# A change to a kernel

A Trainium2 kernel in Tile. Each change is traced through the code before it is run; then its result is given, and at the end why.

## The inputs

From the reference program:

~~~python
D_MODEL = 1024
BATCH = 1
SEQ = 4096
DEPTH = 1
D_MIX = D_MODEL
ATT_HEADS = 8
ATT_HEAD_DIM = 64
ATT_WIDTH = ATT_HEADS * ATT_HEAD_DIM
KV_LATENT = 128
IDX_HEADS = 8
IDX_DIM = 32
TOPK_MAX = 256
Q_BLOCK = 128
SSM_WIDTH = D_MIX - ATT_WIDTH
GROUP_CH = 16
N_GROUPS = SSM_WIDTH // GROUP_CH
STATE = 64
DT_MIN = 0.001
DT_MAX = 0.1
LN_EPS = 1e-5
RMS_EPS = 1e-6
DEEPNORM_ALPHA = (2 * DEPTH) ** 0.25
DEEPNORM_BETA = (8 * DEPTH) ** -0.25
SPLITS = (ATT_WIDTH, KV_LATENT, IDX_HEADS * IDX_DIM, IDX_DIM, IDX_HEADS, ATT_WIDTH, SSM_WIDTH, SSM_WIDTH)
D_IN = sum(SPLITS)
kernel_name = 'hymba_dsa_s5_deepnorm_trunk'
_drawn_inputs = setup_inputs
def setup_inputs(seed: int = 0) -> dict:
    key = jax.random.key(seed)
    ks = jax.random.split(key, 19)
    f = jnp.float32
    L = DEPTH
    nrm = jax.random.normal
    x = nrm(ks[0], (BATCH, SEQ, D_MODEL), f)
    w_in = nrm(ks[1], (L, D_MODEL, D_IN), f) * (D_MODEL ** -0.5)
    kv_norm_g = 1.0 + 0.1 * nrm(ks[2], (L, KV_LATENT), f)
    w_uk = nrm(ks[3], (L, ATT_HEADS, KV_LATENT, ATT_HEAD_DIM), f) * (KV_LATENT ** -0.5)
    w_uv = nrm(ks[4], (L, ATT_HEADS, KV_LATENT, ATT_HEAD_DIM), f) * (KV_LATENT ** -0.5) * DEEPNORM_BETA
    log_dt = jax.random.uniform(ks[5], (L, N_GROUPS), f, minval=math.log(DT_MIN), maxval=math.log(DT_MAX))
    n = jnp.arange(STATE, dtype=f)
    a_re = -0.5 + 0.01 * nrm(ks[6], (L, N_GROUPS, STATE), f)
    a_im = jnp.pi * n + 0.01 * nrm(ks[7], (L, N_GROUPS, STATE), f)
    b_re = nrm(ks[8], (L, N_GROUPS, STATE, GROUP_CH), f) * ((2 * GROUP_CH) ** -0.5)
    b_im = nrm(ks[9], (L, N_GROUPS, STATE, GROUP_CH), f) * ((2 * GROUP_CH) ** -0.5)
    c_re = nrm(ks[10], (L, N_GROUPS, GROUP_CH, STATE), f) * ((2 * STATE) ** -0.5)
    c_im = nrm(ks[11], (L, N_GROUPS, GROUP_CH, STATE), f) * ((2 * STATE) ** -0.5)
    d_skip = nrm(ks[12], (L, N_GROUPS, GROUP_CH), f)
    w_glu = nrm(ks[13], (L, SSM_WIDTH, 2 * SSM_WIDTH), f) * (SSM_WIDTH ** -0.5)
    b_glu = 0.01 * nrm(ks[14], (L, 2 * SSM_WIDTH), f)
    w_out = nrm(ks[15], (L, D_MIX, D_MODEL), f) * (D_MIX ** -0.5) * DEEPNORM_BETA
    ln_g = 1.0 + 0.1 * nrm(ks[16], (L, D_MODEL), f)
    ln_b = 0.01 * nrm(ks[17], (L, D_MODEL), f)
    return {'x': x, 'w_in': w_in, 'kv_norm_g': kv_norm_g, 'w_uk': w_uk, 'w_uv': w_uv,
            'log_dt': log_dt, 'a_re': a_re, 'a_im': a_im, 'b_re': b_re, 'b_im': b_im,
            'c_re': c_re, 'c_im': c_im, 'd_skip': d_skip, 'w_glu': w_glu, 'b_glu': b_glu,
            'w_out': w_out, 'ln_g': ln_g, 'ln_b': ln_b}
def setup_inputs(seed=0):
    import zlib
    import numpy as np
    out = dict(_drawn_inputs(seed))
    spreads = {}
    factors = {'kv_norm_g': 8.0,
     'w_uk': 3.473,
     'w_uv': 2.896,
     'log_dt': 64.0,
     'a_re': 64.0,
     'a_im': 64.0,
     'b_re': 64.0,
     'b_im': 64.0,
     'c_re': 64.0,
     'c_im': 64.0,
     'b_glu': 64.0,
     'ln_b': 5.794}
    for name, (base, spread) in spreads.items():
        noise = np.random.default_rng([zlib.crc32(name.encode()), seed]).standard_normal(out[name].shape)
        drawn = base * np.exp(spread * noise) if base else spread * noise
        out[name] = __import__('jax').numpy.asarray(drawn.astype(out[name].dtype))
    for name, factor in factors.items():
        out[name] = (out[name] * factor).astype(out[name].dtype)
    return out
~~~

## The kernel

This version passes the check below. Parts that the changes do not touch are left out, as marked.

~~~python
import math
from contextlib import ExitStack
import concourse.bass as bass
import concourse.tile as tile
from concourse import mybir
from concourse._compat import with_exitstack
from concourse.masks import make_identity
import concourse._compat as _compat
def _quiet(name, *args, **kwargs):
    pass
_compat.warn_once_per_call_stack = _quiet
_compat.log.warn_once_per_call_stack = _quiet
bass.log.warn_once_per_call_stack = _quiet
FT = mybir.dt.float32
FR = mybir.dt.float32r
BF = mybir.dt.bfloat16
I32 = mybir.dt.int32
AF = mybir.ActivationFunctionType
OP = mybir.AluOpType
AX = mybir.AxisListType
PSUM = bass.MemoryType.PSUM
DRAM = bass.MemoryType.DRAM
P = 128
S = 4096
D = 1024
KD = D // P
NT = S // P
C = 512
NCH = S // C
HEADS = 8
HD = 64
NSEL = 256
G = 32
GC = 16
ST = 64
L = 8
NK = S // L
BIG = 2.0 ** 100
OUTSIDE = -2.0 ** 90
SPARE = -2.0 ** 95
TIE = 2.0 ** -120
TOP = 3.0e38
ROUNDS = 10
AIM = NSEL - 4.5
ALPHA = 2.0 ** 0.25
LN_EPS = 1e-5
RMS_EPS = 1e-6
OFF_Q, OFF_CKV, OFF_QI, OFF_KW, OFF_GA, OFF_U, OFF_GS = 0, 512, 640, 896, 936, 1448, 1960
def ft(ap):
    return ap.bitcast(FT)
# ... lines 51 to 56 left out
):
    nc = tc.nc
    PE, DVE, ACT, POOL, SP = nc.tensor, nc.vector, nc.scalar, nc.gpsimd, nc.sync
    consts = ctx.enter_context(tc.tile_pool(name="consts", bufs=1))
    dram = ctx.enter_context(tc.tile_pool(name="dram", bufs=1, space=DRAM))
    def split(hi, lo, src, scale=1.0):
        ACT.activation(hi, src, AF.Copy, scale=scale)
        if scale == 1.0:
            DVE.tensor_tensor(lo, src, ft(hi), op=OP.subtract)
        else:
            DVE.scalar_tensor_tensor(lo, src, scale, ft(hi), op0=OP.mult, op1=OP.subtract)
    def mm3(ps, lh, ll, rh, rl, first, last):
        PE.matmul(ps, lh, rh, start=first, stop=False)
        PE.matmul(ps, lh, rl, start=False, stop=False)
        PE.matmul(ps, ll, rh, start=False, stop=last)
    ident = consts.tile([P, P], FT, name="ident")
    make_identity(nc, ident)
    ones = consts.tile([P, P], FT, name="ones")
    DVE.memset(ones, 1.0)
    capm = consts.tile([P, P], FT, name="capm")
    DVE.memset(capm, TOP)
    POOL.affine_select(out=capm, in_=capm, pattern=[[-1, P]], compare_op=OP.is_ge, fill=OUTSIDE, base=0,
                       channel_multiplier=1)
    kvg = consts.tile([P, 1], FT, name="kvg")
    SP.dma_start(kvg, kv_g[0].rearrange("(p o) -> p o", o=1))
    epsr = consts.tile([P, 1], FT, name="epsr")
    DVE.memset(epsr, RMS_EPS)
    bigc = consts.tile([P, 1], FT, name="bigc")
    DVE.memset(bigc, BIG)
    epsl = consts.tile([P, 1], FT, name="epsl")
    DVE.memset(epsl, LN_EPS)
    qT_d = dram.tile([512, S], FT, name="qT_d")
    ga_d = dram.tile([512, S], FT, name="ga_d")
    gs_d = dram.tile([512, S], FT, name="gs_d")
    u_d = dram.tile([512, L, NK], FT, name="u_d")
    y_d = dram.tile([512, L, NK], FT, name="y_d")
    c_d = dram.tile([P, S], FT, name="c_d")
    w_d = dram.tile([20, P, 2, KD, P], FT, name="w_d")
    qs_d = dram.tile([NT // 2, P, HEADS, 2 * P], FT, name="qs_d")
    mask_d = dram.tile([S, S], BF, name="mask_d")
    v_d = dram.tile([HEADS, P, NT, P], FT, name="v_d")
    k_d = dram.tile([HEADS, P, S], FT, name="k_d")
    o_d = dram.tile([HEADS, P, S], FT, name="o_d")
    den = consts.tile([P, NT, HEADS], FT, name="den")
    w_v = w_in[0].rearrange("(k p) e -> p k e", p=P)
    x_v = x[0].rearrange("(a p) d -> p a d", p=P)
    COLS = ([("kw", 0, OFF_KW), ("qi", 0, OFF_QI), ("qi", 1, OFF_QI + P), ("ckv", 0, OFF_CKV)]
            + [("u", j, OFF_U + P * j) for j in range(4)] + [("q", j, OFF_Q + P * j) for j in range(4)]
            + [("ga", j, OFF_GA + P * j) for j in range(4)] + [("gs", j, OFF_GS + P * j) for j in range(4)])
    GROUPS = [[2, 3]] + [list(range(4 * c, 4 * c + 4)) for c in range(1, 4)] + [[i, i + 1] for i in range(16, NT, 2)]
    ENG = {}
# ... lines 108 to 112 left out
    one = idxs.enter_context(tc.tile_pool(name="i_one", bufs=1))
    wk = idxs.enter_context(tc.tile_pool(name="i_wk", bufs=2))
    psi = idxs.enter_context(tc.tile_pool(name="i_ps", bufs=2, space=PSUM))
    kst = one.tile([P, S], FR, name="kst")
    wi = one.tile([P, NT, HEADS], FT, name="wi")
    tieb = one.tile([P, S], BF, name="tieb")
    POOL.iota(tieb, pattern=[[1, S]], base=0, channel_multiplier=0, allow_small_or_imprecise_dtypes=True)
    DVE.tensor_scalar(tieb, tieb, -TIE, None, op0=OP.mult)
    slot = one.tile([P, 8], FT, name="slot")
    POOL.iota(slot, pattern=[[1, 8]], base=0, channel_multiplier=0, allow_small_or_imprecise_dtypes=True)
    spare = one.tile([P, 8], FT, name="spare")
    DVE.memset(spare, SPARE)
    neg1 = one.tile([P, 4], FT, name="neg1")
    DVE.memset(neg1, -1.0)
    zc = one.tile([P, NT], FT, name="zc")
    gc = one.tile([P, NT], FT, name="gc")
    ic = one.tile([P, NT], FT, name="ic")
    tcol = one.tile([P, NT], FT, name="tcol")
    ucol = one.tile([P, NT], FT, name="ucol")
    fl = one.tile([P, NT], FT, name="fl")
    sdl = one.tile([P, NT], FT, name="sdl")
# ... lines 134 to 139 left out
    with ExitStack() as ph:
        pz = ph.enter_context(tc.tile_pool(name="z0", bufs=1))
        def zt(name):
            return pz.tile([P, NT], FT, name=name)
        n_, p_, q_, t_, a_, m_ = (zt(f"z{k}") for k in range(6))
        POOL.iota(n_, pattern=[[P, NT]], base=1, channel_multiplier=1, allow_small_or_imprecise_dtypes=True)
        DVE.tensor_scalar(n_, n_, float(NSEL + 1), None, op0=OP.max)
        DVE.reciprocal(p_, n_)
        DVE.tensor_scalar(p_, p_, AIM, None, op0=OP.mult)
        DVE.tensor_scalar(q_, p_, -1.0, 1.0, op0=OP.mult, op1=OP.add)
        DVE.tensor_tensor(q_, p_, q_, op=OP.min)
        ACT.activation(t_, q_, AF.Ln)
        ACT.activation(t_, t_, AF.Sqrt, scale=-2.0)
        DVE.tensor_scalar(q_, t_, 0.04481, 0.99229, op0=OP.mult, op1=OP.add)
        DVE.tensor_tensor(q_, q_, t_, op=OP.mult)
        DVE.tensor_scalar(q_, q_, 1.0, None, op0=OP.add)
        DVE.reciprocal(q_, q_)
        DVE.tensor_scalar(a_, t_, 0.27061, 2.30753, op0=OP.mult, op1=OP.add)
        DVE.tensor_tensor(a_, a_, q_, op=OP.mult)
        DVE.tensor_tensor(zc, t_, a_, op=OP.subtract)
        DVE.tensor_scalar(m_, p_, 0.5, -2.0, op0=OP.is_gt, op1=OP.mult)
        DVE.tensor_scalar(m_, m_, 1.0, None, op0=OP.add)
        DVE.tensor_tensor(zc, zc, m_, op=OP.mult)
        DVE.tensor_tensor(a_, zc, zc, op=OP.mult)
        ACT.activation(a_, a_, AF.Exp, scale=-0.5)
        DVE.scalar_tensor_tensor(ic, a_, 1.0 / math.sqrt(2 * math.pi), n_, op0=OP.mult, op1=OP.mult)
        DVE.reciprocal(gc, ic)
        DVE.tensor_tensor(ic, ic, ucol, op=OP.mult)
        DVE.reciprocal(a_, ucol)
        DVE.tensor_tensor(gc, gc, a_, op=OP.mult)
    def score(i, dst, tie):
        W = P * (i + 1)
        a = i % 2
        if a == 0 or "q" not in score.__dict__ or score.j != i // 2:
            score.q = wk.tile([P, HEADS, 2 * P], FR, name="qst")
            score.j = i // 2
            POOL.dma_start(score.q, qs_d[i // 2])
        qst = score.q
        for s0 in range(0, W, 1024):
            n = min(1024, W - s0)
            for h in range(HEADS):
                pi = psi.tile([P, 1024], FT, name="ps_i")
                for q0 in range(0, n, C):
                    nn = min(C, (n - q0 + 255) // 256 * 256)
                    PE.matmul(pi[:, q0:q0 + nn], qst[:, h, a * P:(a + 1) * P],
                              kst[:, s0 + q0:s0 + q0 + nn], start=True, stop=True)
                r = wk.tile([P, 1024], FT, name="relu")
                ACT.activation(r[:, :n], pi[:, :n], AF.Relu)
                o = dst[:, s0:s0 + n]
                if h == 0 and not tie:
                    DVE.tensor_scalar(o, r[:, :n], wi[:, i, h:h + 1], None, op0=OP.mult)
                else:
                    DVE.scalar_tensor_tensor(o, r[:, :n], wi[:, i, h:h + 1], tieb[:, s0:s0 + n] if h == 0 else o,
                                             op0=OP.mult, op1=OP.add)
        DVE.tensor_tensor(dst[:, W - P:W], dst[:, W - P:W], capm, op=OP.min)
    def store_mask(i, m):
        W = P * (i + 1)
        SP.dma_start(mask_d[i * P:(i + 1) * P, :W], m[:, :W])
    def causal_only(i):
        W = P * (i + 1)
        m = wk.tile([P, S + 16], BF, name="m", bufs=1)
        if W > P:
            DVE.memset(m[:, :W - P], 0.0)
        DVE.tensor_scalar(m[:, W - P:W], capm, 0.0, BIG, op0=OP.is_lt, op1=OP.mult)
        store_mask(i, m)
    def buffers(group):
        per = 2 if P * (group[-1] + 1) <= S // 2 else 1
        out = []
        for k, i in enumerate(group):
            if k % per == 0:
                b = wk.tile([P, S + 16], FT, name="acc", bufs=4)
            o = (k % per) * (S // 2 + 8)
            out.append(b[:, o:o + P * (i + 1) + 8])
        return out
    def select(group):
# ... lines 215 to 221 left out
        st = wk.tile([P, 4, 6], FT, name="s_st")
        mv = wk.tile([P, 4, 2], FT, name="s_mv")
# ... lines 224 to 228 left out
        def new(name, k=1):
            t = wk.tile([P, k, 4] if k > 1 else [P, 4], FT, name=name)
            return t[:, :, :n] if k > 1 else t[:, :n]
        def both(v):
            return v[:, None, :].to_broadcast([P, 2, n])
# ... lines 234 to 239 left out
        for it in range(ROUNDS):
            for k, i in enumerate(group):
                W = P * (i + 1)
                if on_act:
                    junk = wk.tile([P, S], mybir.dt.int8, name="junk_a", bufs=1)
                    ACT.activation(junk[:, :W], xs[k][:, :W], AF.Sign, scale=-1.0, bias=th[:, k:k + 1],
                                   accum_out=ct[:, k:k + 1])
                else:
                    junk = wk.tile([P, S], mybir.dt.uint8, name="junk_d", bufs=1)
# ... lines 249 to 293 left out
        for k, i in enumerate(group):
            W = P * (i + 1)
            v = xs[k]
            mk = wk.tile([P, S + 16], BF, name="m", bufs=1)
            top = wk.tile([P, 8], FT, name="s_top")
            tm = wk.tile([P, 8], I32, name="s_tm")
# ... lines 300 to 308 left out
    def select_any(group):
# ... lines 310 to 313 left out
        def count(dst, thr, op):
            for k, i in enumerate(group):
                W = P * (i + 1)
                junk = wk.tile([P, S], mybir.dt.uint8, name="junk_d", bufs=1)
                t = thr if isinstance(thr, float) else thr[:, k:k + 1]
                DVE.tensor_scalar(junk[:, :W], xs[k][:, :W], t, None, op0=op, op1=OP.add,
                                  accum_out=dst[:, k:k + 1])
        cnt = wk.tile([P, 4], FT, name="s_1")[:, :n]
        ints = wk.tile([P, 5, 4], I32, name="ints")
        key, flip, cand, fb, upd = (ints[:, r, :n] for r in range(5))
# ... lines 324 to 332 left out
        DVE.tensor_tensor(fb, key, flip, op=OP.bitwise_xor)
# ... lines 334 to 336 left out
        for k, i in enumerate(group):
            W = P * (i + 1)
            v = xs[k][:, :W]
            eq = wk.tile([P, S], mybir.dt.uint8, name="junk_d", bufs=1)[:, :W]
            m = wk.tile([P, S + 16], BF, name="m", bufs=1)
# ... lines 342 to 348 left out
    with ExitStack() as ph:
        xp = ph.enter_context(tc.tile_pool(name="p_x", bufs=1))
        wp = ph.enter_context(tc.tile_pool(name="p_w", bufs=2))
        sm = ph.enter_context(tc.tile_pool(name="p_s", bufs=1))
        pst = ph.enter_context(tc.tile_pool(name="p_t", bufs=2, space=PSUM))
        pse = ph.enter_context(tc.tile_pool(name="p_e", bufs=2, space=PSUM))
        selh = sm.tile([P, 4, P], FR, name="selh")
        sell = sm.tile([P, 4, P], FR, name="sell")
        kselh = sm.tile([P, P], FR, name="kselh")
        ksell = sm.tile([P, P], FR, name="ksell")
# ... lines 359 to 367 left out
        def sweep(c, cols):
            cs = slice(c * C, (c + 1) * C)
            xh = xp.tile([P, KD, C], FR, name="xh")
            xl = xp.tile([P, KD, C], FR, name="xl")
            for a in range(4):
                xs = xp.tile([P, D], FT, name="xs", bufs=2)
                SP.dma_start(xs, x_v[:, 4 * c + a, :])
                for k in range(0, KD, 4):
                    ps = pst.tile([P, 4, P], FT, name="ps_x")
# ... lines 377 to 379 left out
            for e in cols:
                n, j, off = COLS[e]
                w = wp.tile([P, 2, KD, P], FR, name="w")
                if c == 0:
                    wst = xp.tile([P, D], FT, name="xs", bufs=2).rearrange("p (k e) -> p k e", k=KD)
# ... lines 385 to 389 left out
                ps = pse.tile([P, C], FT, name="ps_e")
                for k in range(KD):
                    mm3(ps, w[:, 0, k, :], w[:, 1, k, :], xh[:, k, :], xl[:, k, :], k == 0, k == KD - 1)
                if n == "qi":
                    qh = sm.tile([P, C], FR, name="qh")
                    ql = sm.tile([P, C], FR, name="ql")
                    split(qh, ql, ps, 32 ** -0.5)
                    for h in range(4):
                        p2 = pst.tile([P, C], FT, name="ps_x")
                        PE.matmul(p2, selh[:, h, :], qh, start=True, stop=False)
                        PE.matmul(p2, sell[:, h, :], ql, start=False, stop=True)
                        st = sm.tile([P, C], FT, name="st", bufs=3)
# ... lines 402 to 404 left out
                elif n == "kw":
                    kwf = sm.tile([P, C], FT, name="st", bufs=3)
                    DVE.tensor_copy(kwf, ps)
                    kh = sm.tile([P, C], FR, name="qh")
                    kl = sm.tile([P, C], FR, name="ql")
                    split(kh, kl, ps)
                    p2 = pst.tile([P, C], FT, name="ps_x")
# ... lines 412 to 414 left out
                    p2 = pst.tile([P, C], FT, name="ps_x")
# ... lines 416 to 419 left out
                elif n == "ckv":
                    craw = sm.tile([P, C], FT, name="st", bufs=3)
                    ACT.activation(craw, ps, AF.Copy)
                    sq = sm.tile([P, C], FT, name="sq")
                    ACT.activation(sq, ps, AF.Square)
                    p2 = pst.tile([P, C], FT, name="ps_x")
# ... lines 426 to 430 left out
                else:
                    st = sm.tile([P, C], FT, name="st", bufs=3)
# ... lines 433 to 439 left out
                    if n == "q":
                        ACT.activation(st, ps, AF.Copy, scale=HD ** -0.5)
# ... lines 442 to 453 left out
    lost = one.tile([P, NT], FT, name="lost")
    lo1 = one.tile([P, 1], FT, name="lo1")
    lo2 = one.tile([1, 1], I32, name="lo2")
# ... lines 457 to 460 left out
    DVE.tensor_tensor(lost, lost, lost, op=OP.mult)
    DVE.tensor_scalar(sdl, sdl, 2.0 ** -70, None, op0=OP.is_lt)
    DVE.tensor_tensor(lost, lost, sdl, op=OP.add)
    DVE.tensor_scalar(lost, lost, 0.0625, None, op0=OP.is_gt)
    DVE.tensor_reduce(lo1, lost, axis=AX.X, op=OP.add)
    pl = psi.tile([P, 1024], FT, name="ps_i")
# ... lines 467 to 473 left out
    GH = 8
    with ExitStack() as ph:
        one = ph.enter_context(tc.tile_pool(name="s_o", bufs=1))
        sgn = one.tile([P, 1], FT, name="sgn")
        DVE.memset(sgn[0:64], -1.0)
        DVE.memset(sgn[64:128], 1.0)
        nsgn = one.tile([P, 1], FT, name="nsgn")
        DVE.memset(nsgn[0:64], 1.0)
        DVE.memset(nsgn[64:128], -1.0)
        mcol = one.tile([P, L], FT, name="mcol")
        DVE.tensor_reduce(mcol, ident.rearrange("p (c t) -> p t c", t=L), axis=AX.X, op=OP.add)
        jm = one.tile([P, P], FT, name="jm")
        DVE.tensor_copy(jm[:, 0:64], ident[:, 64:128])
        DVE.tensor_copy(jm[:, 64:128], ident[:, 0:64])
        PR = one.tile([P, L + 1, G], FT, name="PR")
        PI = one.tile([P, L + 1, G], FT, name="PI")
        R64 = one.tile([P, 2, G], FT, name="R64")
        R512 = one.tile([P, 2, G], FT, name="R512")
        BB = one.tile([P, G, GC], FT, name="BB")
        BBs = one.tile([P, G, GC], FT, name="BBs")
        Cn = one.tile([P, G, GC], FT, name="Cn")
        Cs = one.tile([P, G, GC], FT, name="Cs")
        drep = one.tile([P, G], FT, name="drep")
        with ExitStack() as pr:
            pp = pr.enter_context(tc.tile_pool(name="s_p", bufs=1))
            psp = pr.enter_context(tc.tile_pool(name="s_pp", bufs=2, space=PSUM))
            def transposed(src, rows, name):
                ps = psp.tile([P, P], FT, name="ps_s")
                PE.transpose(ps[:, :rows], src, ident[:rows, :rows])
                t = pp.tile([P, rows], FT, name=name)
                DVE.tensor_copy(t, ps[:, :rows])
                return t
            def dup(src, name):
                t = pp.tile([G, 2, ST], FT, name=name + "_n")
                SP.dma_start(t[:, 0, :], src[0])
                SP.dma_start(t[:, 1, :], src[0])
                return transposed(t.rearrange("g a p -> g (a p)"), G, name)
            are = dup(a_re, "are")
            aim = dup(a_im, "aim")
            dn0 = pp.tile([G, GC], FT, name="dn0")
            SP.dma_start(dn0, d_skip[0])
            dn = pp.tile([G, GC, L], FT, name="dn")
            DVE.tensor_copy(dn, dn0[:, :, None].to_broadcast([G, GC, L]))
            DVE.tensor_copy(drep, transposed(dn.rearrange("g a p -> g (a p)"), G, "dr"))
            dt = pp.tile([P, G], FT, name="dt")
            SP.dma_start(dt, log_dt[0:1, :].to_broadcast([P, G]))
            def new(name):
                return pp.tile([P, G], FT, name=name)
            e_i = pp.tile([P, G], I32, name="e_i")
# ... lines 523 to 543 left out
            ki = pp.tile([P, G], I32, name="ki")
# ... lines 545 to 550 left out
            def wrap(t):
                DVE.tensor_scalar(m1, t, math.pi, -2 * math.pi, op0=OP.is_gt, op1=OP.mult)
                DVE.tensor_tensor(t, t, m1, op=OP.add)
                DVE.tensor_scalar(m1, t, -math.pi, 2 * math.pi, op0=OP.is_lt, op1=OP.mult)
                DVE.tensor_tensor(t, t, m1, op=OP.add)
                DVE.tensor_scalar(t, t, 3.1415925, -3.1415925, op0=OP.min, op1=OP.max)
# ... lines 557 to 566 left out
            def cmul(orr, oi, ar, ai, br, bi):
                t1, t2, t3, t4 = new("t1"), new("t2"), new("t3"), new("t4")
                DVE.tensor_tensor(t1, ar, br, op=OP.mult)
                DVE.tensor_tensor(t2, ai, bi, op=OP.mult)
                DVE.tensor_tensor(t3, ar, bi, op=OP.mult)
                DVE.tensor_tensor(t4, ai, br, op=OP.mult)
                DVE.tensor_tensor(orr, t1, t2, op=OP.subtract)
                DVE.tensor_tensor(oi, t3, t4, op=OP.add)
# ... lines 575 to 577 left out
            def cube(dst, sr, si):
                q = pp.tile([P, 2, 2, G], FT, name="qq")
                cmul(q[:, 0, 0, :], q[:, 0, 1, :], sr, si, sr, si)
                cmul(q[:, 1, 0, :], q[:, 1, 1, :], q[:, 0, 0, :], q[:, 0, 1, :], q[:, 0, 0, :], q[:, 0, 1, :])
                cmul(dst[:, 0, :], dst[:, 1, :], q[:, 1, 0, :], q[:, 1, 1, :], q[:, 1, 0, :], q[:, 1, 1, :])
# ... lines 583 to 600 left out
            Br = pp.tile([P, G, GC], FT, name="Br")
            Bs = pp.tile([P, G, GC], FT, name="Bs")
# ... lines 603 to 606 left out
            def bc(v):
                return v[:, :, None].to_broadcast([P, G, GC])
            t6 = pp.tile([P, G, GC], FT, name="t6")
# ... lines 610 to 615 left out
            for j in range(4):
                g8 = slice(8 * j, 8 * j + 8)
                a = pp.tile([P, 2, 2, ST], FT, name="cnat")
                for dst, src in ((a[:, 0, 0], c_re), (a[:, 0, 1], c_im), (a[:, 1, 0], c_im), (a[:, 1, 1], c_re)):
                    SP.dma_start(dst, src[0, g8].rearrange("g c p -> (g c) p"))
                for v, dst in enumerate((Cn, Cs)):
                    ps = psp.tile([P, P], FT, name="ps_s")
# ... lines 623 to 628 left out
        mt = ph.enter_context(tc.tile_pool(name="s_m", bufs=2))
        tmp = ph.enter_context(tc.tile_pool(name="s_t", bufs=1))
        us = ph.enter_context(tc.tile_pool(name="s_u", bufs=2))
        ps4 = ph.enter_context(tc.tile_pool(name="s_4", bufs=3, space=PSUM))
        psr = ph.enter_context(tc.tile_pool(name="s_r", bufs=2, space=PSUM))
        NB = G // GH
        def u_view(t, b):
            return t[b * GH * GC:(b + 1) * GH * GC].rearrange("(g c) t k -> (c t) g k", g=GH)
        def load_u(b):
            U = us.tile([P, GH, NK], FT, name="U")
            SP.dma_start(U, u_view(u_d, b))
            return U
        class Batch:
            pass
        def prepare(b):
            q = Batch()
            gs = slice(b * GH, (b + 1) * GH)
            M1 = tmp.tile([P, GH, GC, L], FT, name="M1")
            CAt = tmp.tile([P, GH, GC, L], FT, name="CAt")
            BBr = tmp.tile([P, GH, GC, L], FT, name="BBr")
            Kr = tmp.tile([P, GH, P], FT, name="Kr")
            Bc = tmp.tile([P, GH, P], FT, name="Bc")
            q.CA = mt.tile([P, GH, GC, L], FT, name="CA")
            q.Tz = mt.tile([P, GH, P], FT, name="Tz")
            q.RM = [mt.tile([P, GH, P], FT, name=f"RM{k}") for k in range(3)]
            q.BU = mt.tile([P, GH, NK], FT, name="BU")
            q.XP = mt.tile([P, GH, NK], FT, name="XP")
            def bc2(v):
                return v[:, gs, None].to_broadcast([P, GH, GC])
            t7 = tmp.tile([P, GH, GC], FT, name="t7")
            t8 = tmp.tile([P, GH, P], FT, name="t8")
            v7 = tmp.tile([P, G], FT, name="v7")
# ... lines 661 to 674 left out
            for k, (r, i_) in enumerate(((PR[:, L, :], PI[:, L, :]), (R64[:, 0, :], R64[:, 1, :]),
                                         (R512[:, 0, :], R512[:, 1, :]))):
                v8 = tmp.tile([P, G], FT, name="v8")
# ... lines 678 to 684 left out
            for h in range(GH // 4):
                pb = ps4.tile([P, 4, P], FT, name="ps_4")
                pk = ps4.tile([P, 4, P], FT, name="ps_4")
# ... lines 688 to 704 left out
            U = load_u(b)
            for g in range(GH):
                pb = ps4.tile([P, NK], FT, name="ps_4")
# ... lines 708 to 710 left out
        def states(q):
            BU4 = q.BU.rearrange("p g (a b) -> p g a b", b=8)
            XP4 = q.XP.rearrange("p g (a b) -> p g a b", b=8)
            E1 = [mt.tile([P, GH, 64], FT, name=f"E1_{v}") for v in range(2)]
            E2 = [mt.tile([P, GH, 8], FT, name=f"E2_{v}") for v in range(2)]
            X3 = mt.tile([P, GH, 8], FT, name="X3")
            X2 = mt.tile([P, GH, 8, 8], FT, name="X2")
            E1v = E1[1].rearrange("p g (a b) -> p g a b", b=8)
            steps = []
            def chain(k, at, add, n, excl):
                for s in range(1, 8):
                    def step(s=s):
                        cur, o = at(s - 1), at(s)
                        pr_ = psr.tile([P, GH, 64], FT, name="ps_r")
                        for g in range(GH):
                            PE.matmul(pr_[:, g, :n], q.RM[k][:, g, :], cur[:, g], start=True, stop=True)
                        DVE.tensor_tensor(o, pr_[:, :, :n], add(s - 1 if excl else s), op=OP.add)
                    steps.append(step)
# ... lines 729 to 737 left out
        def outputs(q, b):
            U = load_u(b)
            y = us.tile([P, GH, NK], FT, name="y", bufs=1)
            for g in range(GH):
                pb = ps4.tile([P, NK], FT, name="ps_4")
                PE.matmul(pb, q.Tz[:, g, :], U[:, g, :], start=True, stop=False)
                PE.matmul(pb, q.CA[:, g].rearrange("p c t -> p (c t)"), q.XP[:, g, :], start=False, stop=True)
                ACT.activation(y[:, g, :], pb, AF.Gelu_apprx_tanh)
            SP.dma_start(u_view(y_d, b), y)
# ... lines 747 to 753 left out
    with ExitStack() as ph:
        wp = ph.enter_context(tc.tile_pool(name="vw", bufs=1))
        wk = ph.enter_context(tc.tile_pool(name="vk", bufs=3))
        ps_v = ph.enter_context(tc.tile_pool(name="vp", bufs=4, space=PSUM))
        wvs = wp.tile([P, HEADS, HD], FT, name="wvs")
        SP.dma_start(wvs, w_uv[0].rearrange("h c d -> c h d"))
        wvh = wp.tile([P, HEADS, HD], FR, name="wvh")
        wvl = wp.tile([P, HEADS, HD], FR, name="wvl")
        split(wvh, wvl, wvs)
        wks = wp.tile([P, HEADS, 2, HD], FT, name="wks")
        for r in range(2):
            SP.dma_start(wks[:, :, r, :], w_uk[0].rearrange("h c d -> c h d"))
        wkh = wp.tile([P, HEADS, 2 * HD], FR, name="wkh")
        wkl = wp.tile([P, HEADS, 2 * HD], FR, name="wkl")
        wkf = wks.rearrange("p h r d -> p h (r d)")
        split(wkh, wkl, wkf)
        for c in range(NCH):
            cs = slice(c * C, (c + 1) * C)
            cf = wk.tile([P, C], FT, name="cf")
            SP.dma_start(cf, c_d[:, cs])
            ch = wk.tile([P, C], FR, name="ch")
            cl = wk.tile([P, C], FR, name="cl")
            split(ch, cl, cf)
            for h in range(HEADS):
                ps = ps_v.tile([P, C], FT, name="ps_v")
                mm3(ps, wkh[:, h, :], wkl[:, h, :], ch, cl, True, True)
                kt = wk.tile([P, C], FR, name="kt")
# ... lines 781 to 783 left out
            for a in range(4):
                bs = slice(a * P, (a + 1) * P)
                ps = ps_v.tile([P, HEADS, HD], FT, name="ps_v")
                mm3(ps, ch[:, bs], cl[:, bs], wvh, wvl, True, True)
                st = wk.tile([P, HEADS, P], FR, name="vst")
                split(st[:, :, 0:HD], st[:, :, HD:P], ps)
                SP.dma_start(v_d[:, :, 4 * c + a, :].rearrange("h p v -> p h v"), ft(st))
    with ExitStack() as ph:
        kp = ph.enter_context(tc.tile_pool(name="a_h", bufs=8))
        qp = ph.enter_context(tc.tile_pool(name="a_q", bufs=2))
        wk = ph.enter_context(tc.tile_pool(name="a_k", bufs=2))
        ps_s = ph.enter_context(tc.tile_pool(name="a_s", bufs=3, space=PSUM))
        ps_t = ph.enter_context(tc.tile_pool(name="a_t", bufs=3, space=PSUM))
        ps_o = ph.enter_context(tc.tile_pool(name="a_o", bufs=2, space=PSUM))
        KT, V, Q = {}, {}, {}
        def load_kv(h, k):
            KT[h, k] = kp.tile([P, 1024], FR, name="KT")
            POOL.dma_start(KT[h, k], k_d[h, :, k * 1024:(k + 1) * 1024])
            V[h, k] = kp.tile([P, 8, P], FR, name="V")
            POOL.dma_start(V[h, k], v_d[h, :, 8 * k:8 * k + 8, :])
        def load_q(h, k):
            Qf = qp.tile([P, 1024], FT, name="Qf", bufs=1)
            for r in range(2):
                SP.dma_start(Qf[64 * r:64 * r + 64], qT_d[h * HD:(h + 1) * HD, k * 1024:(k + 1) * 1024])
            QH = qp.tile([P, 1024], FR, name="QH")
            QL = qp.tile([P, 1024], FR, name="QL")
            split(QH, QL, Qf)
            Q[h, k] = (QH, QL)
        def score_units(h, j, Ps):
            units = []
            for a in range(2):
                i = 2 * j + a
                W = P * (i + 1)
                nch = (W + C - 1) // C
                st = {}
                def unit(k, a=a, i=i, W=W, nch=nch, st=st):
                    if k == 0:
                        st["mb"] = wk.tile([P, S], BF, name="mb")
                        SP.dma_start(st["mb"][:, :W], mask_d[i * P:(i + 1) * P, :W])
                        Ps.append(wk.tile([P, S], FT, name="sc", bufs=4))
                        st["mx"] = wk.tile([P, 8], FT, name="mx")
                    mb, mx, sc = st["mb"], st["mx"], Ps[a]
                    QH, QL = Q[h, j // 4]
                    qs = slice((j % 4) * 256 + a * P, (j % 4) * 256 + (a + 1) * P)
                    s0 = k * C
                    n = min(C, W - s0)
                    nn = (n + 255) // 256 * 256
                    ps = ps_s.tile([P, C], FT, name="ps_s")
                    kk = KT[h, s0 // 1024][:, s0 % 1024:s0 % 1024 + nn]
                    PE.matmul(ps[:, :nn], QH[:, qs], kk, start=True, stop=False)
                    PE.matmul(ps[:, :nn], QL[:, qs], kk, start=False, stop=True)
                    DVE.tensor_tensor_reduce(sc[:, s0:s0 + n], ps[:, :n], mb[:, s0:s0 + n], 1.0,
                                             -TOP if k == 0 else mx[:, k - 1:k], OP.subtract, OP.max,
                                             mx[:, k:k + 1])
                    if k == nch - 1:
                        nm = wk.tile([P, 1], FT, name="nm")
                        DVE.tensor_scalar(nm, mx[:, k:k + 1], -1.0, None, op0=OP.mult)
                        ACT.activation(sc[:, :W], sc[:, :W], AF.Exp, bias=nm, accum_out=den[:, i, h:h + 1])
                        if a == 0:
                            POOL.memset(sc[:, W:W + P], 0.0)
                units += [lambda k=k, unit=unit: unit(k) for k in range(nch)]
            return units
        def value_units(h, j, Ps):
            nb = 2 * j + 2
            st = {}
            def unit(b):
                if b == 0:
                    st["po"] = ps_o.tile([P, 256], FT, name="ps_o")
                po = st["po"]
                pt = ps_t.tile([P, 2, 2, P], FT, name="ps_t")
                for e in range(2):
                    for a in range(2):
                        PE.transpose(pt[:, e, a, :], Ps[a][:, (b + e) * P:(b + e + 1) * P], ident)
                ph_ = wk.tile([P, 2, 256], FR, name="ph", bufs=4)
                pl_ = wk.tile([P, 2, 256], FR, name="pl", bufs=4)
                split(ph_, pl_, pt.rearrange("p e a t -> p e (a t)"))
                for e in range(2):
                    v = V[h, (b + e) // 8][:, (b + e) % 8, :]
                    PE.matmul(po, v, ph_[:, e, :], start=(b + e == 0), stop=False)
                    PE.matmul(po, v, pl_[:, e, :], start=False, stop=(b + e == nb - 1))
                if b + 2 == nb:
                    ot = wk.tile([P, 256], FT, name="ot")
                    ACT.activation(ot, po, AF.Copy)
                    SP.dma_start(o_d[h, :, j * 256:(j + 1) * 256], ot)
            return [lambda b=b: unit(b) for b in range(0, nb, 2)]
        work = [(h, j) for h in range(HEADS) for j in range(NT // 2)]
        load_kv(0, 0)
        load_q(0, 0)
        before = []
        for h, j in work:
            if j % 4 == 0:
                k = j // 4
                if k < 3:
                    load_kv(h, k + 1)
                    load_q(h, k + 1)
                elif h + 1 < HEADS:
                    load_kv(h + 1, 0)
                    load_q(h + 1, 0)
            Ps = []
            now = score_units(h, j, Ps)
            both_ = [(k / len(now), 0, u) for k, u in enumerate(now)]
            both_ += [((k + 0.5) / len(before), 1, u) for k, u in enumerate(before)]
            for _, _, u in sorted(both_, key=lambda t: t[:2]):
                u()
            before = value_units(h, j, Ps)
        for u in before:
            u()
    with ExitStack() as ph:
        wp = ph.enter_context(tc.tile_pool(name="o_w", bufs=1))
        st = ph.enter_context(tc.tile_pool(name="o_s", bufs=1))
        ld = ph.enter_context(tc.tile_pool(name="o_l", bufs=1))
        wk = ph.enter_context(tc.tile_pool(name="o_k", bufs=2))
        ps_g = ph.enter_context(tc.tile_pool(name="o_g", bufs=2, space=PSUM))
        ps_y = ph.enter_context(tc.tile_pool(name="o_y", bufs=2, space=PSUM))
        def weights(src, rows, name):
            n = rows // P
            wh = wp.tile([P, n, D], FR, name=name + "h")
            wl = wp.tile([P, n, D], FR, name=name + "l")
            for k in range(n):
                s = st.tile([P, D], FT, name="wstage", bufs=1)
                SP.dma_start(s, src[k * P:(k + 1) * P, :])
                split(wh[:, k, :], wl[:, k, :], s)
            return wh, wl
        wg = weights(w_glu[0], 512, "wg")
        wo = weights(w_out[0], D, "wo")
        bg = wp.tile([P, 8], FT, name="bg")
        SP.dma_start(bg, b_glu[0].rearrange("(e p) -> p e", p=P))
        lg = wp.tile([P, D], FT, name="lg")
        SP.dma_start(lg, ln_g[0:1, :].to_broadcast([P, D]))
        lb = wp.tile([P, D], FT, name="lb")
        SP.dma_start(lb, ln_b[0:1, :].to_broadcast([P, D]))
        DVE.reciprocal(den, den)
        eh = wp.tile([HEADS, 4, 2, HD], FT, name="eh")
# ... lines 917 to 921 left out
        for c in range(NCH):
            cs = slice(c * C, (c + 1) * C)
            ks = slice(c * C // L, (c + 1) * C // L)
            rT = wk.tile([HEADS, C], FT, name="rT")
            ps = ps_g.tile([P, C], FT, name="ps_g")
# ... lines 927 to 929 left out
            yt = ld.tile([P, 4, L, C // L], FT, name="yt")
            for e in range(4):
                SP.dma_start(yt[:, e], y_d[e * P:(e + 1) * P, :, ks])
            yh = ld.tile([P, 4, C], FR, name="yh")
            yl = ld.tile([P, 4, C], FR, name="yl")
# ... lines 935 to 938 left out
            mh = ld.tile([P, 8, C], FR, name="mh")
            ml = ld.tile([P, 8, C], FR, name="ml")
            for e in range(4):
                pv = ps_g.tile([P, C], FT, name="ps_g")
                pg = ps_g.tile([P, C], FT, name="ps_g")
# ... lines 944 to 947 left out
                gs = wk.tile([P, C], FT, name="gs")
                SP.dma_start(gs, gs_d[e * P:(e + 1) * P, cs])
                sg = wk.tile([P, C], FT, name="sg")
# ... lines 951 to 954 left out
            for e in range(4):
                ga = wk.tile([P, C], FT, name="ga")
                SP.dma_start(ga, ga_d[e * P:(e + 1) * P, cs])
                oh = wk.tile([P, C], FT, name="oh")
                ol = wk.tile([P, C], FT, name="ol")
# ... lines 960 to 962 left out
                pr = ps_g.tile([P, C], FT, name="ps_g")
# ... lines 964 to 968 left out
            for a in range(4):
                i = 4 * c + a
                xs = wk.tile([P, D], FT, name="xs")
                SP.dma_start(xs, x[0, i * P:(i + 1) * P, :])
                py = ps_y.tile([P, D], FT, name="ps_y")
# ... lines 974 to 979 left out
                stt = wk.tile([P, 2, 6], FT, name="stt")
                for n in range(2):
                    DVE.bn_stats(stt[:, n, :], xs[:, n * C:(n + 1) * C])
                mv = wk.tile([P, 2], FT, name="mv")
                DVE.bn_aggr(mv, stt.rearrange("p a b -> p (a b)"))
                rs = wk.tile([P, 1], FT, name="rs")
# ... lines 986 to 991 left out
_INS = ['x', 'w_in', 'kv_norm_g', 'w_uk', 'w_uv', 'log_dt', 'a_re', 'a_im', 'b_re', 'b_im', 'c_re', 'c_im', 'd_skip',
        'w_glu', 'b_glu', 'w_out', 'ln_g', 'ln_b']
_OUTS = [((1, 4096, 1024), 'float32')]
def kernel(**inputs):
# ... lines 996 to 1002 left out
    for name in _INS:
        a = _np.ascontiguousarray(inputs[name])
        arrays[f"in_{name}_dram"] = a
        args.append(nc.dram_tensor(f"in_{name}_dram", a.shape, _mybir.dt.from_np(a.dtype), kind="ExternalInput").ap())
    for i, (shape, dtype) in enumerate(_OUTS):
        dt = _mybir.dt.from_np(_np.dtype(dtype))
        args.append(nc.dram_tensor(f"out_{i}_dram", shape, dt, kind="ExternalOutput").ap())
# ... lines 1010 to 1015 left out
~~~

## The check

Each version is built for the chip and then run in the instruction-level simulator with its race detector on. The run must end, and the outputs must be finite and agree with the reference within bounds. A version can fail by a data race, a semaphore race, a deadlock, NaN or inf, wrong values, a read of memory that it has not written, or a refusal by the build. The simulator fills memory that was never written with NaN and refuses most reads of bytes that still belong to an earlier tile. Tile gives a tile its slot at its first write; tiles of one tag take their slots in the order in which the code first writes them, while other ready work may be reordered; a deadlock over slots is found when the kernel is built.

## Change 1, to the kernel above

~~~diff
--- before.py
+++ after.py
@@ -97,7 +97,6 @@
     v_d = dram.tile([HEADS, P, NT, P], FT, name="v_d")
     k_d = dram.tile([HEADS, P, S], FT, name="k_d")
     o_d = dram.tile([HEADS, P, S], FT, name="o_d")
-    den = consts.tile([P, NT, HEADS], FT, name="den")
     w_v = w_in[0].rearrange("(k p) e -> p k e", p=P)
     x_v = x[0].rearrange("(a p) d -> p a d", p=P)
     COLS = ([("kw", 0, OFF_KW), ("qi", 0, OFF_QI), ("qi", 1, OFF_QI + P), ("ckv", 0, OFF_CKV)]
@@ -438,7 +437,7 @@
                                      st.rearrange("p (t k) -> p t k", t=L))
                         continue
                     if n == "q":
-                        ACT.activation(st, ps, AF.Copy, scale=HD ** -0.5)
+                        ACT.activation(st, ps, AF.Copy, scale=-HD ** -0.5)
                     else:
                         ACT.activation(st, ps, AF.Silu)
                     dst = {"q": qT_d, "ga": ga_d, "gs": gs_d}[n]
@@ -788,13 +787,19 @@
                 st = wk.tile([P, HEADS, P], FR, name="vst")
                 split(st[:, :, 0:HD], st[:, :, HD:P], ps)
                 SP.dma_start(v_d[:, :, 4 * c + a, :].rearrange("h p v -> p h v"), ft(st))
+    EX, LEAD, HOLD, AHEAD, MB = 1024, 5, 2, 2, 4
+    PE_E, DVE_E, ACT_E = (mybir.EngineType.PE, mybir.EngineType.DVE, mybir.EngineType.Activation)
+    dens = ctx.enter_context(tc.tile_pool(name="dens", bufs=1))
+    den = dens.tile([P, NT, HEADS], FT, name="den")
+    denp = dens.tile([P, NT, HEADS, 4], FT, name="denp")
+    DVE.memset(denp, 0.0)
     with ExitStack() as ph:
         kp = ph.enter_context(tc.tile_pool(name="a_h", bufs=8))
         qp = ph.enter_context(tc.tile_pool(name="a_q", bufs=2))
         wk = ph.enter_context(tc.tile_pool(name="a_k", bufs=2))
-        ps_s = ph.enter_context(tc.tile_pool(name="a_s", bufs=3, space=PSUM))
+        ps_s = ph.enter_context(tc.tile_pool(name="a_s", bufs=4, space=PSUM))
         ps_t = ph.enter_context(tc.tile_pool(name="a_t", bufs=3, space=PSUM))
-        ps_o = ph.enter_context(tc.tile_pool(name="a_o", bufs=2, space=PSUM))
+        ps_o = ph.enter_context(tc.tile_pool(name="a_o", bufs=1, space=PSUM))
         KT, V, Q = {}, {}, {}
         def load_kv(h, k):
             KT[h, k] = kp.tile([P, 1024], FR, name="KT")
@@ -809,85 +814,123 @@
             QL = qp.tile([P, 1024], FR, name="QL")
             split(QH, QL, Qf)
             Q[h, k] = (QH, QL)
-        def score_units(h, j, Ps):
-            units = []
-            for a in range(2):
-                i = 2 * j + a
-                W = P * (i + 1)
-                nch = (W + C - 1) // C
-                st = {}
-                def unit(k, a=a, i=i, W=W, nch=nch, st=st):
-                    if k == 0:
-                        st["mb"] = wk.tile([P, S], BF, name="mb")
-                        SP.dma_start(st["mb"][:, :W], mask_d[i * P:(i + 1) * P, :W])
-                        Ps.append(wk.tile([P, S], FT, name="sc", bufs=4))
-                        st["mx"] = wk.tile([P, 8], FT, name="mx")
-                    mb, mx, sc = st["mb"], st["mx"], Ps[a]
-                    QH, QL = Q[h, j // 4]
-                    qs = slice((j % 4) * 256 + a * P, (j % 4) * 256 + (a + 1) * P)
-                    s0 = k * C
-                    n = min(C, W - s0)
-                    nn = (n + 255) // 256 * 256
-                    ps = ps_s.tile([P, C], FT, name="ps_s")
-                    kk = KT[h, s0 // 1024][:, s0 % 1024:s0 % 1024 + nn]
-                    PE.matmul(ps[:, :nn], QH[:, qs], kk, start=True, stop=False)
-                    PE.matmul(ps[:, :nn], QL[:, qs], kk, start=False, stop=True)
-                    DVE.tensor_tensor_reduce(sc[:, s0:s0 + n], ps[:, :n], mb[:, s0:s0 + n], 1.0,
-                                             -TOP if k == 0 else mx[:, k - 1:k], OP.subtract, OP.max,
-                                             mx[:, k:k + 1])
-                    if k == nch - 1:
-                        nm = wk.tile([P, 1], FT, name="nm")
-                        DVE.tensor_scalar(nm, mx[:, k:k + 1], -1.0, None, op0=OP.mult)
-                        ACT.activation(sc[:, :W], sc[:, :W], AF.Exp, bias=nm, accum_out=den[:, i, h:h + 1])
-                        if a == 0:
-                            POOL.memset(sc[:, W:W + P], 0.0)
-                units += [lambda k=k, unit=unit: unit(k) for k in range(nch)]
-            return units
-        def value_units(h, j, Ps):
-            nb = 2 * j + 2
-            st = {}
-            def unit(b):
-                if b == 0:
-                    st["po"] = ps_o.tile([P, 256], FT, name="ps_o")
-                po = st["po"]
+        class Pair:
+            def __init__(self, h, j):
+                self.h, self.j, self.nb = h, j, 2 * j + 2
+                self.W = [P * (2 * j + 1), P * (2 * j + 2)]
+                self.nch = [(w + C - 1) // C for w in self.W]
+                self.exps = [[], []]
+                self.parts = {}
+            def rows(self, pool, dtype, name, **kw):
+                if self.W[1] <= S // 2:
+                    t = pool.tile([P, S], dtype, name=name, **kw)
+                    return [t[:, :S // 2], t[:, S // 2:]]
+                return [pool.tile([P, S], dtype, name=name, **kw) for _ in range(2)]
+            def start(self):
+                j = self.j
+                self.sc = self.rows(wk, FT, "sc", bufs=4)
+                self.mb = self.rows(wk, BF, "mb", bufs=MB)
+                for a in range(2):
+                    i = 2 * j + a
+                    SP.dma_start(self.mb[a][:, :self.W[a]], mask_d[i * P:(i + 1) * P, :self.W[a]])
+                self.mx = wk.tile([P, 2, 9], FT, name="mx", bufs=4)
+                POOL.memset(self.sc[0][:, self.W[0]:self.W[1]], 0.0)
+            def score(self, a, k):
+                h, j, W = self.h, self.j, self.W[a]
+                if a == 0 and k == 0:
+                    self.start()
+                mx = self.mx[:, a]
+                QH, QL = Q[h, j // 4]
+                qs = slice((j % 4) * 256 + a * P, (j % 4) * 256 + (a + 1) * P)
+                s0 = k * C
+                n = min(C, W - s0)
+                nn = (n + 255) // 256 * 256
+                ps = ps_s.tile([P, C], FT, name="ps_s")
+                kk = KT[h, s0 // 1024][:, s0 % 1024:s0 % 1024 + nn]
+                PE.matmul(ps[:, :nn], QH[:, qs], kk, start=True, stop=False)
+                PE.matmul(ps[:, :nn], QL[:, qs], kk, start=False, stop=True)
+                DVE.tensor_tensor_reduce(self.sc[a][:, s0:s0 + n], ps[:, :n], self.mb[a][:, s0:s0 + n], 1.0, TOP,
+                                         OP.add, OP.min, mx[:, k:k + 1])
+                nch = self.nch[a]
+                if k == nch - 1:
+                    nm = mx[:, 0:1]
+                    if nch > 1:
+                        nm = mx[:, 8:9]
+                        DVE.tensor_reduce(nm, mx[:, :nch], axis=AX.X, op=OP.min)
+                    self.exps[a] = [(nm, r, e0) for r, e0 in enumerate(range(0, W, EX))]
+            def exp(self, a):
+                nm, r, e0 = self.exps[a].pop(0)
+                v = self.sc[a][:, e0:min(e0 + EX, self.W[a])]
+                ACT.activation(v, v, AF.Exp, scale=-1.0, bias=nm,
+                               accum_out=denp[:, 2 * self.j + a, self.h, r:r + 1])
+            def turn(self, b):
                 pt = ps_t.tile([P, 2, 2, P], FT, name="ps_t")
                 for e in range(2):
                     for a in range(2):
-                        PE.transpose(pt[:, e, a, :], Ps[a][:, (b + e) * P:(b + e + 1) * P], ident)
+                        PE.transpose(pt[:, e, a, :], self.sc[a][:, (b + e) * P:(b + e + 1) * P], ident)
                 ph_ = wk.tile([P, 2, 256], FR, name="ph", bufs=4)
                 pl_ = wk.tile([P, 2, 256], FR, name="pl", bufs=4)
                 split(ph_, pl_, pt.rearrange("p e a t -> p e (a t)"))
+                self.parts[b] = ph_, pl_
+            def value(self, b):
+                h, j = self.h, self.j
+                if b == 0:
+                    self.po = ps_o.tile([P, 256], FT, name="ps_o")
+                ph_, pl_ = self.parts.pop(b)
                 for e in range(2):
                     v = V[h, (b + e) // 8][:, (b + e) % 8, :]
-                    PE.matmul(po, v, ph_[:, e, :], start=(b + e == 0), stop=False)
-                    PE.matmul(po, v, pl_[:, e, :], start=False, stop=(b + e == nb - 1))
-                if b + 2 == nb:
+                    PE.matmul(self.po, v, ph_[:, e, :], start=(b + e == 0), stop=False)
+                    PE.matmul(self.po, v, pl_[:, e, :], start=False, stop=(b + e == self.nb - 1))
+                if b + 2 == self.nb:
                     ot = wk.tile([P, 256], FT, name="ot")
-                    ACT.activation(ot, po, AF.Copy)
+                    ACT.activation(ot, self.po, AF.Copy)
                     SP.dma_start(o_d[h, :, j * 256:(j + 1) * 256], ot)
-            return [lambda b=b: unit(b) for b in range(0, nb, 2)]
-        work = [(h, j) for h in range(HEADS) for j in range(NT // 2)]
+        pairs = [Pair(h, j) for h in range(HEADS) for j in range(NT // 2)]
+        ends = [0]
+        scores = []
+        for n, p in enumerate(pairs):
+            for a in range(2):
+                scores += [(n, a, k) for k in range(p.nch[a])]
+            ends.append(len(scores))
+        waiting = []
+        done = 0
+        def exp_next(force=False):
+            if waiting and (force or waiting[0][0] <= done):
+                _, p, a = waiting.pop(0)
+                p.exp(a)
+        def score_next():
+            nonlocal done
+            n, a, k = scores[done]
+            p = pairs[n]
+            if a == 0 and k == 0 and n % 4 == 0:
+                m = n + 4
+                if m < len(pairs):
+                    load_kv(pairs[m].h, pairs[m].j // 4)
+                    load_q(pairs[m].h, pairs[m].j // 4)
+            p.score(a, k)
+            done += 1
+            if k == p.nch[a] - 1:
+                waiting.extend((done + HOLD, p, a) for _ in p.exps[a])
         load_kv(0, 0)
         load_q(0, 0)
-        before = []
-        for h, j in work:
-            if j % 4 == 0:
-                k = j // 4
-                if k < 3:
-                    load_kv(h, k + 1)
-                    load_q(h, k + 1)
-                elif h + 1 < HEADS:
-                    load_kv(h + 1, 0)
-                    load_q(h + 1, 0)
-            Ps = []
-            now = score_units(h, j, Ps)
-            both_ = [(k / len(now), 0, u) for k, u in enumerate(now)]
-            both_ += [((k + 0.5) / len(before), 1, u) for k, u in enumerate(before)]
-            for _, _, u in sorted(both_, key=lambda t: t[:2]):
-                u()
-            before = value_units(h, j, Ps)
-        for u in before:
-            u()
+        values = []
+        for n, p in enumerate(pairs):
+            following = ends[min(n + 2, len(pairs))] - ends[n + 1]
+            values += [(p, b, ends[n + 1] + LEAD + following * b // p.nb) for b in range(0, p.nb, 2)]
+        with tc.manual_schedule(engines={PE_E, DVE_E, ACT_E}):
+            for n in range(-AHEAD, len(values)):
+                if n + AHEAD < len(values):
+                    p, b, want = values[n + AHEAD]
+                    while done < min(want, len(scores)):
+                        score_next()
+                        exp_next()
+                    while any(e and e[0][2] < (b + 2) * P for e in p.exps):
+                        exp_next(True)
+                    p.turn(b)
+                exp_next()
+                if n >= 0:
+                    p, b, _ = values[n]
+                    p.value(b)
     with ExitStack() as ph:
         wp = ph.enter_context(tc.tile_pool(name="o_w", bufs=1))
         st = ph.enter_context(tc.tile_pool(name="o_s", bufs=1))
@@ -912,6 +955,7 @@
         SP.dma_start(lg, ln_g[0:1, :].to_broadcast([P, D]))
         lb = wp.tile([P, D], FT, name="lb")
         SP.dma_start(lb, ln_b[0:1, :].to_broadcast([P, D]))
+        DVE.tensor_reduce(den, denp, axis=AX.X, op=OP.add)
         DVE.reciprocal(den, den)
         eh = wp.tile([HEADS, 4, 2, HD], FT, name="eh")
         for hp in range(4):
~~~

### Trace

**Step 1. Hunks, in order.**
1. `den` leaves `consts`.
2. The stored q gets `scale=-HD ** -0.5`.
3. Pool `dens` holds `den` and `denp` [P, NT, 8, 4], which is zeroed on DVE.
4. PSUM pools: `a_s` goes from 3 to 4 bufs and `a_o` from 2 to 1; `a_t` stays at 3.
5. `score_units`/`value_units` become class `Pair`. Tag `sc` keeps 4 bufs, `mb` goes from 2 to 4, and `mx` becomes [P,2,9] with 4 bufs. Min replaces max, and the Exp runs in 1024-column pieces.
6. The drive loop becomes `values` with score targets, inside `tc.manual_schedule(engines={PE_E, DVE_E, ACT_E})`.
7. `denp` is reduced into `den` before the reciprocal.

**Step 2. Does the sign change hold together?**
Python reads `-HD ** -0.5` as -(64^-0.5) = -0.125, so PSUM holds -s. The mask is 0 or BIG, and `OP.add, OP.min` gives -s, or about BIG where excluded. The row minimum is -max(s). `AF.Exp, scale=-1.0, bias=nm` gives exp(s - max), and 0 at BIG. `qT_d` is read only by `load_q`. The arithmetic closes.

**Step 3. Is `mx` written before it is read?**
`nch` is at most 8, so columns 0..7 are written by scores. Column 8 is written by the `tensor_reduce` over `mx[:, :nch]`, and with `nch == 1` column 0 is used. These are DVE outputs in SBUF, and Tile adds the waits. Closed.

**Step 4. Are `denp` and `den` complete?**
W of at most 4096 in pieces of 1024 gives r = 0..3. Unused pieces stay 0.0 from `DVE.memset(denp, 0.0)`. The final reduce over the last axis yields [P, NT, 8], the shape of `den`. Closed.

**Step 5. Are there enough PSUM banks?**
`ps_s` [P,512] fp32 is one bank, times 4. `ps_t` [P,2,2,128] is one bank, times 3. `ps_o` takes one. That makes 8, the number the Trainium skill's PSUM page gives. Closed.

**Step 6. SBUF, in bytes per partition.**
- `wk`: sc 65536, mb 32768, ph 8192, pl 8192, ot 2048, mx 4×96 = 384. Sum 117120.
- `kp`: 16×4096 = 65536. `qp`: 4096+8192+8192 = 20480. Running sum 203136.
- Printed constants: 1536+128 = 1664. `dens`: 1024+4096 = 5120.

The total is 209920. The SBUF page leaves about 224 - 16 = 208 KiB, or about 212,800, so about 2,900 remain. The index pool must already be closed here, because the old total of about 189 KB with `kst` and `tieb` (24576) would have exceeded the limit.

The output phase: `wp` 108576, `st` 4096, `ld` 57344, `wk` 33024, plus 6784, is 209824. Both fit on the printed tiles.

**Step 7. Are there enough K, V and Q slots?**
A load runs at every fourth pair, four pairs ahead. Eight KT and V slots cover a whole head of four plus the next head's loads. Older Q halves are released by scores already earlier in PE order. No failure appears here.

**Step 8. Can scores run ahead of `sc` slots in the upper half of a head?**
The target is `ends[n + 1] + LEAD + following * b // p.nb`, so the last targets of pair n reach into pair n+2. From j = 8 each pair takes two `sc` tiles, so pairs n and n+1 fill all 4 slots.

Take j=8: nb=18, and pair 9 has 5+5 = 10 scores.
- b=12: 5 + 120//18 = 11, one score of pair 10.
- b=14: 5 + 140//18 = 12, two.
- b=16: 5 + 160//18 = 13, three.

The first of these has DVE waiting for pair 8's `sc` while turns 12, 14 and 16 are still to come. PE needs three `ps_s` slots (of 4) and three `ps_t` slots. Those three `ps_t` slots come from turns 6, 8 and 10, whose DVE splits precede the blocked reduce. `value(8)` and `value(10)` use parts already split. PE therefore reaches turn 16, the last reader of pair 8, and the slots free. It closes, with no `ps_t` slot to spare.

**Step 9. And j=14?**
nb=30, and pair 15 has 8+8 = 16 scores. Targets pass pair 15's end at b=24 (5+12=17), 26 (5+13=18) and 28 (5+14=19). Again three turns follow the block, and it closes the same way.

**Step 10. And j=15, where the next pair is j=0 of the next head?**
Here `following` is the score count of j=0: W = 128 and 256, one chunk each, so 2. At b=0 the target is already `ends[n+1] + 5`. The five scores are:
- 0, 1: j=0, chunks (0,0) and (1,0).
- 2, 3: j=1, W = 384 and 512, one chunk each.
- 4: j=2, a=0, k=0 (W = 640, two chunks).

Score 4 calls `start()` for j=2, which asks for a new `sc` tile. The slots at that point: j=15 holds two, since W[1] = 4096 is above `S // 2`; j=0 holds one and j=1 holds one. That is 4 of 4. Neither j=0 nor j=1 can be released, because their turns come after all of j=15's. The j=2 tile must wait for j=15.

**Step 11. Can j=15 release a tile?**
Both of its tiles are read by every `turn`, b = 0, 2, ..., 30, and turn(0) comes after score 4 in the code. With PE, DVE and ACT held to the written order, DVE reaches `tensor_tensor_reduce(self.sc[a][:, s0:s0 + n], ...)` of j=2 and stops. Before it, `POOL.memset(self.sc[0]...)` waits for the same slot. The DVE half of turn(0)'s `split(ph_, pl_, ...)` stands behind that reduce.

PE can do turns 0, 2 and 4 into the three `ps_t` tiles. `value(0)` follows turn 4 (`AHEAD` = 2) and needs `pl_` of turn 0, which DVE has not written. Even without it, turn 6 needs a `ps_t` slot that the missing subtract holds. So turn 30 is never reached, j=15's `sc` is never released, and DVE never moves.

**Step 12. Could another order break the cycle?**
Leaving POOL or SP free does not help, since the cycle lies in the DVE and PE orders plus the slot count. Only reordering DVE would, and the context names DVE among its engines. This arises at the first head's end, with seven heads still to come.

**Step 13. Weighing.**
Signs, shapes, PSUM banks and printed SBUF sums hold. The fixed `LEAD = 5` across the long-to-short head boundary demands a fifth `sc` tile out of four, ahead of all sixteen turns that would free one. That wait cycle depends on no timing, and slot deadlocks are found at build. The forecast is a deadlock. The remaining doubt is how strictly the manual schedule pins DVE order.

Verdict before the run: it deadlocks (chance of passing: 9 in 100).

### Result

The version deadlocked.

~~~text
DeadlockException: Deadlock detected!
Tile V_28714 (needed by I-28715, InstDMACopy from kernel.py::808) is waiting for a slot of tag 'V' (without tag= or offset=, a tile's tag is its name) of pool 'a_h' (bufs=8); all of that tag's slots are held by V_24663, V_24676, V_24805, V_25282, V_26042, V_27082, V_27477, V_27954.
Tile KT_31384 (needed by I-31385, InstDMACopy from kernel.py::806) is waiting for a slot of tag 'KT' (without tag= or offset=, a tile's tag is its name) of pool 'a_h' (bufs=8); all of that tag's slots are held by KT_26040, KT_27080, KT_27475, KT_27952, KT_28712, KT_29752, KT_30147, KT_30624.
Tile sc_27163 (needed by I-27168, InstMemset from kernel.py::837) is waiting for a slot of tag 'sc' (without tag= or offset=, a tile's tag is its name) of pool 'a_k' (bufs=4); all of that tag's slots are held by sc_26799, sc_26800, sc_27091, sc_27133.
Tile Qf_27956 (needed by I-27957, InstDMACopy from kernel.py::812) is waiting for a slot of tag 'Qf' (without tag= or offset=, a tile's tag is its name) of pool 'a_q' (bufs=1); all of that tag's slots are held by Qf_27479.
Tile mb_27687 (needed by I-27688, InstDMACopy from kernel.py::835) is waiting for a slot of tag 'mb' (without tag= or offset=, a tile's tag is its name) of pool 'a_k' (bufs=4); all of that tag's slots are held by mb_27164, mb_27417, mb_27487, mb_27595.
If the tiles on a line above must be live at the same time, raise bufs= for their tag or give some of them another tag.
  line 1054, in kernel: with _tile.TileContext(nc, schedule_with_timeline_sim=True) as tc:
~~~

## Trying a fix

Steps 10 and 11 found it: sc_27163, wanted by InstMemset for j=2, waits on sc_26799 and sc_26800 (j=15), sc_27091 (j=0) and sc_27133 (j=1). The target must stop before pairs whose tiles exceed four. Clamping where targets are made also removes steps 8 and 9's close calls.

~~~diff
--- before.py
+++ after.py
@@ -917,5 +917,10 @@
         for n, p in enumerate(pairs):
             following = ends[min(n + 2, len(pairs))] - ends[n + 1]
-            values += [(p, b, ends[n + 1] + LEAD + following * b // p.nb) for b in range(0, p.nb, 2)]
+            last, room = n, 4
+            while last < len(pairs) and room >= 1 + (pairs[last].W[1] > S // 2):
+                room -= 1 + (pairs[last].W[1] > S // 2)
+                last += 1
+            values += [(p, b, min(ends[n + 1] + LEAD + following * b // p.nb, ends[last]))
+                       for b in range(0, p.nb, 2)]
         with tc.manual_schedule(engines={PE_E, DVE_E, ACT_E}):
             for n in range(-AHEAD, len(values)):
~~~

For j=15 the clamp admits j=0 and j=1, 2+1+1 = 4 tiles; j=2 starts only after turn 30. Every slot of sc, mx, ps_t, ph and ps_o then waits on work earlier in the code. Pair n's own scores always fit, so its exponentials exist before its turns. No space is added. Hidden risks are the free POOL and SP order, SBUF totals resting on left-out lines, and values the build never reached. Chance of passing: 85 in 100.

The patched version passed the check.

The run confirms that the slot cycle is gone and shows no second fault behind it; the patched version was not run on a chip. The clamp cures the fault. It gives up some overlap: from j=7 to j=14 it also holds back scores of the pair after next, among them those that steps 8 and 9 found could be issued at j=8 and j=14. The literal 4 in `room` repeats `bufs=4` of `sc`; the two have to change together.

## Why change 1 failed

Under `tc.manual_schedule` each listed engine keeps the written order, so a tile that waits for a slot needs a release of its tag that does not depend on work that a listed engine holds behind the waiting write. This comes from the printed code and the message's count of held slots. Before the change, scoring ran one pair ahead, at two `sc` tiles per pair, and no manual schedule was used.

On a chip. The build stops while the instructions are being ordered, so no program exists and nothing reaches a chip.

The trace in hindsight. The forecast was right, by the real cause. Steps 10 and 11 decided it, and both hold on printed lines. Recounted, the sums in steps 5, 6, 8 and 9 (8 banks; 209920 and 209824 bytes; targets 11 to 13 and 17 to 19) agree with the code. Step 13 left open how strictly the schedule pins DVE; the result fits strict order. In step 6 the sums cover printed tiles only, and the close of the index pool, in lines left out, was inferred; the patched version passed with the same tiles, which bears out that they fit.

To carry over. When a manual schedule issues producers a fixed count ahead, count the slots of each tag where long work meets short: a lead of five scores can span three tiles while the current pair still holds two of four.
